# A change to a kernel

A Trainium2 kernel in raw Bass. Each change is traced through the code before it is run; then its result is given, and at the end why.

## The inputs

From the reference program:

~~~python
D_MODEL = 1024
BATCH = 1
SEQ = 1024
DEPTH = 1
CHUNK = 64
N_MEM = 256
EPS = 1e-6
NEG = -1e30
A_HEADS = 8
A_KV_HEADS = 2
A_HEAD_DIM = 64
A_WINDOW = 128
A_WIN_CHUNKS = A_WINDOW // CHUNK
A_WIDTH = A_HEADS * A_HEAD_DIM
B_HEADS = 4
B_QK_DIM = 64
B_V_DIM = 2 * B_QK_DIM
B_WIDTH = B_HEADS * B_V_DIM
B_QBLOCK = 128
M_HEADS = 4
M_HEAD_DIM = 128
M_WIDTH = M_HEADS * M_HEAD_DIM
MIX_WIDTH = A_WIDTH + B_WIDTH + M_WIDTH
IN_SIZES = [
    A_WIDTH,
    A_KV_HEADS * A_HEAD_DIM,
    A_KV_HEADS * A_HEAD_DIM,
    A_WIDTH,
    2 * B_HEADS * B_QK_DIM,
    2 * B_HEADS * B_QK_DIM,
    B_WIDTH,
    B_WIDTH,
    M_WIDTH,
    M_WIDTH,
]
IN_COLS = int(sum(IN_SIZES))
IN_SPLITS = [int(v) for v in np.cumsum(IN_SIZES)[:-1]]
kernel_name = "hybrid_swa_sink_diffattn_memxattn_block"
_drawn_inputs = setup_inputs
def setup_inputs(seed: int = 0) -> dict:
    key = jax.random.key(seed)
    ks = jax.random.split(key, 16)
    f32 = jnp.float32
    x = jax.random.normal(ks[0], (BATCH, SEQ, D_MODEL), f32)
    mem = jax.random.normal(ks[1], (BATCH, N_MEM, D_MODEL), f32)
    w_in = jax.random.normal(ks[2], (DEPTH, D_MODEL, IN_COLS), f32) * D_MODEL ** -0.5
    g_norm = 1.0 + 0.02 * jax.random.normal(ks[3], (DEPTH, D_MODEL), f32)
    a_sinks = 0.5 * jax.random.normal(ks[4], (DEPTH, A_HEADS), f32)
    b_lambda_q1 = 0.1 * jax.random.normal(ks[5], (DEPTH, B_QK_DIM), f32)
    b_lambda_k1 = 0.1 * jax.random.normal(ks[6], (DEPTH, B_QK_DIM), f32)
    b_lambda_q2 = 0.1 * jax.random.normal(ks[7], (DEPTH, B_QK_DIM), f32)
    b_lambda_k2 = 0.1 * jax.random.normal(ks[8], (DEPTH, B_QK_DIM), f32)
    b_subln_g = 1.0 + 0.02 * jax.random.normal(ks[9], (DEPTH, B_V_DIM), f32)
    g_mem = 1.0 + 0.02 * jax.random.normal(ks[10], (DEPTH, D_MODEL), f32)
    w_mem_kv = jax.random.normal(ks[11], (DEPTH, D_MODEL, 2 * M_WIDTH), f32) * D_MODEL ** -0.5
    w_out = jax.random.normal(ks[12], (DEPTH, MIX_WIDTH, D_MODEL), f32) * MIX_WIDTH ** -0.5
    g_final = 1.0 + 0.02 * jax.random.normal(ks[13], (D_MODEL,), f32)
    return {"x": x, "mem": mem, "w_in": w_in, "g_norm": g_norm, "a_sinks": a_sinks,
            "b_lambda_q1": b_lambda_q1, "b_lambda_k1": b_lambda_k1,
            "b_lambda_q2": b_lambda_q2, "b_lambda_k2": b_lambda_k2,
            "b_subln_g": b_subln_g, "g_mem": g_mem, "w_mem_kv": w_mem_kv,
            "w_out": w_out, "g_final": g_final}
def setup_inputs(seed=0):
    import zlib
    import numpy as np
    out = dict(_drawn_inputs(seed))
    spreads = {}
    factors = {'g_norm': 5.28,
     'a_sinks': 8.0,
     'b_lambda_q1': 8.0,
     'b_lambda_q2': 3.511,
     'b_lambda_k2': 5.393,
     'b_subln_g': 8.0,
     'g_mem': 8.0,
     'g_final': 2.741}
    for name, (base, spread) in spreads.items():
        noise = np.random.default_rng([zlib.crc32(name.encode()), seed]).standard_normal(out[name].shape)
        drawn = base * np.exp(spread * noise) if base else spread * noise
        out[name] = __import__('jax').numpy.asarray(drawn.astype(out[name].dtype))
    for name, factor in factors.items():
        out[name] = (out[name] * factor).astype(out[name].dtype)
    return out
~~~

## The kernel

This version passes the check below. Parts that the changes do not touch are left out, as marked.

~~~python
import concourse.bass as bass
from concourse import mybir
from contextlib import ExitStack
from math import prod
F32 = mybir.dt.float32
F32R = mybir.dt.float32r
ALU = mybir.AluOpType
ACT = mybir.ActivationFunctionType
AX = mybir.AxisListType
P = 128
SEQ, D, MEM = 1024, 1024, 256
KT = D // P
ST = SEQ // P
HALF = 512
EPS = 1e-6
CHUNK = 64
HEADS = 4
# ... lines 18 to 25 left out
TILES = [("bk", BK, True), ("bq", BQ, True), ("bv", BV, False), ("aq", AQ, True),
         ("ag", AG, True), ("mq", MQ, False), ("mg", MG, False), ("bg", BG, False)]
NT = len(TILES)
BUSY = (14, 2, 2)
PRE_TILES = 10
# ... lines 31 to 37 stand in the diff
    (2, 1, 1): [("b_combine", 1)],
    (2, 1, 3): [("b_spread", 0, 0)],
    (3, 0, 0): [("b_scores", 2, 0)],
    (3, 0, 1): [("b_scores", 3, 0), ("b_combine", 2)],
# ... lines 42 to 124 left out
S_RING, T_RING, PT_RING = 3, 2, 2
assert NS % S_RING == 0 and NTB % T_RING == 0 and NPT % PT_RING == 0 and PRE_T % T_RING == 0
NMIX = len(PT_MIX)
def build(nc, x, mem, w_in, g_norm, a_sinks, lq1, lk1, lq2, lk2, subln_g, g_mem, w_mem_kv, w_out,
# ... lines 129 to 134 left out
    w_mem_v = w_mem_kv.rearrange("l (k p) n -> p (l k) n", p=P)
# ... lines 136 to 148 left out
    with ctx:
        def sem(name):
            return ctx.enter_context(nc.semaphore(name))
        place[0] += 96
        w_raw = sb("w_raw", [P, 2, KT * P])
        w_hi = sb("w_hi", [P, 2, KT * P], F32R)
        w_lo = sb("w_lo", [P, 2, KT * P], F32R)
# ... lines 156 to 158 left out
        ident = sb("ident", [P, P])
# ... lines 160 to 187 left out
        x_hi = sb("x_hi", [P, KT, SEQ], F32R)
# ... lines 189 to 192 left out
        mk_raw = sb("mk_raw", [P, HEADS, MEM])
        mv_raw = sb("mv_raw", [P, HEADS, 2, P])
# ... lines 195 to 201 left out
        a_v = sb("a_v", [P, 2 * ST, P])
# ... lines 203 to 213 left out
        mem_hi = q_b[:, :, :].rearrange("p a n -> p (a n)").rearrange("p (k n) -> p k n", k=KT)
        mem_lo = k_b[:, :, :].rearrange("p a n -> p (a n)").rearrange("p (k n) -> p k n", k=KT)
        mem_raw = [sb_over(f"mem_raw{n}", [P, D], begins["p_hi"] + n * D * 4, begins["mk_raw"]) for n in range(2)]
        mv_t = gates["m"]
# ... lines 218 to 221 left out
        row_stats = m_probs[:, :, :].rearrange("p a n -> p (a n)").rearrange("p (t n) -> p t n", n=8)
        mem_spread, mem_rstd = a_probs[:, 0:2, :], a_probs[:, 2:4, :].rearrange("p a n -> p (a n)")
        gain_picks = mv_t.rearrange("p (k n) -> p k n", n=P)
        gain_rows = a_band[:, 0, :]
        raw_w = [w_raw[:, n, :].rearrange("p (k n) -> p k n", k=KT) for n in range(2)]
        a_v_raw = sb_over("a_v_raw", [P, 2, KT, P], begins["a_v"], begins["a_band"])
        x_raw_hi = sb_over("x_raw_hi", [P, KT, SEQ], begins["x_hi"], begins["x_lo"])
        x_raw_lo = sb_over("x_raw_lo", [P, KT, SEQ], begins["x_lo"], begins["logits"])
        raw_w += [a_v_raw[:, n, :, :] for n in range(2)]
        raw_w += [t[:, :, SEQ - (2 - n) * P:SEQ - (1 - n) * P] for t in (x_raw_hi, x_raw_lo) for n in range(2)]
        raw_w += raw_w[0:2]
        av_t = b_out
# ... lines 234 to 237 left out
        wo_begins += [begins["x_hi"] + n * WO for n in range(2 * KT * SEQ * 4 // WO)]
# ... lines 239 to 244 left out
        spread_end = begins["mk_raw"] + 2 * HEADS * MEM * 4
        mix_raw = [sb_over("mix_raw0", [P, SPILL_TILES, P], spread_end - MIX_RAW, spread_end),
                   sb_over("mix_raw1", [P, SPILL_TILES, P], begins["b_bias"], main_end)]
        mix_hi = [sb_over("mix_hi0", [P, MIX_TILES, P], begins["v_hi"], begins["x_hi"], F32R),
# ... lines 249 to 258 left out
        assert main_end <= nc.sbuf_usable_end, main_end
        acc = ctx.enter_context(nc.psum_tensor("acc", [P, 2, HALF], F32))
        score = ctx.enter_context(nc.psum_tensor("score", [P, S_RING, HALF], F32))
        trans = ctx.enter_context(nc.psum_tensor("trans", [P, T_RING, HALF], F32))
# ... lines 263 to 269 stand in the diff
        w_hi_done = sem("w_hi_done")
        w_lo_done = sem("w_lo_done")
        mem_full = [sem("mem_full0"), sem("mem_full1")]
        rows_full = [sem(f"rows_full{t}") for t in range(ST)]
        mem_w_full = [sem(f"mem_w_full{n}") for n in range(2, MEM_TILES)]
# ... lines 275 to 290 left out
        w_lo_half = sem("w_lo_half")
        acc_full = sem("acc_full")
        acc_part = sem("acc_part")
        acc_free = sem("acc_free")
        t_full = sem("t_full")
        t_hi = sem("t_hi")
        t_free = sem("t_free")
# ... lines 298 to 356 left out
        def at(number, h, per_turn, before=0):
# ... lines 358 to 361 left out
        def _(sp):
            def load_tile(view, slot, cols, split):
                dst = w_raw[:, slot, :].rearrange("p (k n) -> p k n", k=KT)
                if split is not None:
                    for c in range(2):
                        sp.dma_start(dst[:, :, c * DK:(c + 1) * DK], view[:, :, bass.ds(cols + c * split, DK)])\
                          .then_inc(raw_full[slot], 16)
                else:
                    for c in range(2):
# ... lines 371 to 381 stand in the diff
            sp.dma_start(mem_raw[1][:, :], mem_rows[:, 1, :]).then_inc(mem_full[1], 16)
            sp.wait_ge(gain_zeroed, 1)
            for n, g in enumerate((g_norm, g_mem)):
                sp.dma_start(gain_rows[n * KT:(n + 1) * KT, :], g.rearrange("l (k p) -> (l k) p", p=P))\
# ... lines 386 to 393 left out
            for par, col in enumerate((AV, AK)):
                sp.wait_ge(w_lo_done, 1 + par)
                load_tile(w_in_v, par, col, None)
# ... lines 397 to 402 left out
            for w in range(2):
                sp.wait_ge(w_lo_done, PRE_TILES - 1 + w)
                load_tile(w_in_v, w, TILES[w][1], 4 * DK)
            def load_head_tile(w, h):
                name, col, two = TILES[w % NT]
                step = DK if two else P
                sp.wait_ge(w_lo_done, at(w - 2, h, NT, PRE_TILES))
                load_tile(w_in_v, w % 2, h * step + (col + (step if w >= NT else 0)), 4 * DK if two else None)
            def spill(g, h):
# ... lines 412 to 415 left out
                sp.dma_start(mixed_v[:, bass.ds(h * 3 + "abm".index(g), 1), :],
                             gates[g][:, :].rearrange("p (a n) -> p a n", a=1)).then_inc(spilled[g], 16)
            with sp.Fori(0, HEADS - 1) as h:
# ... lines 419 to 436 left out
            def load_mix(par, t):
                sp.dma_start(mix_raw[par][:, :, :], mixed_v[:, :, bass.ds(t * P, P)]).then_inc(mix_full[par], 16)
            def load_residual(par, t):
                sp.dma_start(x_res[:, par:par + 1, :], x_rows[:, bass.ds(t, 1), :]).then_inc(res_full[par], 16)
            H = HEADS - 1
            sp.wait_ge(w_lo_done, n_tiles - 1)
# ... lines 443 to 445 left out
            sp.wait_ge(mkv_lo, 2 * HEADS)
# ... lines 447 to 450 left out
            sp.wait_ge(s_free_dve, len(S_BY_DVE) * HEADS)
            load_mix(1, 1)
            sp.wait_ge(s_full, NS * HEADS)
            load_wo(3)
            sp.wait_ge(acc_full, PRE_ACC + 2 * NT * HEADS)
            for j in range(4, MIX_TILES):
                load_wo(j)
            sp.wait_ge(t_free, PRE_T + NTB * HEADS)
            sp.wait_ge(pt_done, NMIX * HEADS)
            sp.wait_ge(a_mixed, 4 * HEADS)
# ... lines 461 to 486 left out
        def _(act):
            def take_w_hi(slot):
                for s in range(2):
                    cols = slice(s * HALF, (s + 1) * HALF)
                    act.activation(w_hi[:, slot, cols], w_raw[:, slot, cols], ACT.Copy).then_inc(w_hi_done, 1)
            def w_hi_half(n, s):
                slot = n % 2
                if s == 0:
# ... lines 495 to 500 left out
                    if n >= 2:
                        act.wait_ge(acc_full, n - 1 if n < PRE_TILES else n + 1)
                ks = slice(s * KT // 2, (s + 1) * KT // 2)
                act.activation(w_hi[:, slot, s * HALF:(s + 1) * HALF].rearrange("p (k n) -> p k n", n=P),
                               raw_w[n if n < PRE_TILES else slot][:, ks, :], ACT.Copy).then_inc(w_hi_done, 1)
# ... lines 506 to 508 left out
            def row_squares(raw, t, full):
                act.wait_ge(full, 16)
# ... lines 511 to 519 left out
            def mem_bank_hi(b):
                if b == 0:
                    act.wait_ge(gain_made, 1)
                act.wait_ge(t_full, b + 1)
# ... lines 524 to 528 left out
            def x_bank_hi(pair, b):
                if pair == 3 and b == 0:
                    act.wait_ge(w_lo_done, MEM_TILES)
                n = 4 + 4 * pair + b
                act.wait_ge(t_full, n + 1)
                act.activation(x_hi[:, 2 * b:2 * b + 2, pair * 2 * P:(pair + 1) * 2 * P],
                               pre_t[n].rearrange("p (k n) -> p k n", k=2), ACT.Copy).then_inc(t_hi, 1)
# ... lines 536 to 588 left out
            def mix_hi_part(par, js, full):
                act.wait_ge(mix_full[par], full)
                act.activation(mix_hi[par][:, js, :], mix_raw[par][:, js, :], ACT.Copy).then_inc(mix_hi_done, 1)
            def gates_hi_part(par, t):
                act.activation(mix_hi[par][:, SPILL_TILES:MIX_TILES, :], gate_rows[:, :, bass.ds(t * P, P)], ACT.Copy)\
                   .then_inc(mix_hi_done, 1)
            def wo_hi_part(j):
                act.wait_ge(wo_full[j - 1], 16 if j % 3 else 32)
# ... lines 597 to 603 stand in the diff
                       .then_inc(mkv_hi, 1)
                    act.activation(mv_hi[:, :, :].rearrange("p a n -> p (a n)"),
                                   mv_raw[:, bass.ds(h, 1), :, :].rearrange("p h a n -> p (h a n)"), ACT.Copy)\
                       .then_inc(mkv_hi, 1)
                def weights(w):
                    slot = w % 2
                    act.wait_ge(raw_full[slot], raw_at(w, h))
                    act.wait_ge(acc_full, at(2 * w - 3, h, 2 * NT, PRE_ACC))
                    take_w_hi(slot)
                def evacuate(w, s):
                    name = TILES[w][0]
                    cols = slice(s * HALF, (s + 1) * HALF)
                    if name in ("bv", "aq"):
                        return
                    act.wait_ge(acc_full, at(2 * w + s, h, 2 * NT, PRE_ACC))
                    if name == "bk":
                        for c in range(2):
                            for half in range(2):
                                act.activation(k_b[half * DK:(half + 1) * DK, c, cols],
                                               acc[c * DK:(c + 1) * DK, s, :], ACT.Copy).then_inc(acc_part, 1)
                    elif name == "bq":
                        for c in range(2):
                            act.activation(q_b[c * DK:(c + 1) * DK, c, cols], acc[c * DK:(c + 1) * DK, s, :],
                                           ACT.Copy, scale=QK_SCALE).then_inc(acc_part, 1)
                    elif name == "mq":
                        act.wait_ge(s_full, at(S_AT[("b", 7, 1, 1)], h, NS))
                        act.activation(q_m_hi[:, cols], acc[:, s, :], ACT.Copy).then_inc(acc_part, 1)
                    else:
                        g = name[0]
                        act.wait_ge(spilled[g], h * 16)
                        act.activation(gates[g][:, cols], acc[:, s, :], ACT.Tanh, scale=0.5).then_inc(acc_part, 1)
# ... lines 635 to 644 left out
                def take_hi(step, out, n=HALF):
                    bank = T_AT[step] % T_RING
                    act.wait_ge(t_full, at(T_AT[step], h, NTB, PRE_T))
                    act.activation(out, trans[:, bank, 0:n], ACT.Copy).then_inc(t_hi, 1)
# ... lines 649 to 652 left out
                def p_slot_free(n):
                    if n < PT_RING:
                        act.wait_ge(pt_done, h * NMIX)
                        act.wait_ge(t_full, h * NTB + PRE_T)
# ... lines 657 to 660 left out
                    else:
                        act.wait_ge(t_full, at(T_AT[last], h, NTB, PRE_T))
# ... lines 663 to 667 left out
                def m_norm(m):
                    act.wait_ge(m_neg_made, at(m, h, 4))
                    bank = S_AT[("m", m)] % S_RING
                    if m > 0:
                        act.wait_ge(t_full, at(T_AT[("m_spread", m - 1)], h, NTB, PRE_T))
                    else:
                        act.wait_ge(t_full, h * NTB + PRE_T)
# ... lines 675 to 690 left out
                def b_finish(s):
                    cols = slice(s * HALF, (s + 1) * HALF)
                    act.wait_ge(t_free, at(T_AT[("b_squares", s)], h, NTB, PRE_T))
                    act.activation(inv_rms[:, cols], inv_rms[:, cols], ACT.Sqrt).then_inc(rms_made, 1)
                for s in order:
# ... lines 696 to 715 left out
                    elif s[0] == "mix_first":
                        act.wait_ge(pt_done, at(PT_MIX[("b_spread", 3, 3)], h, NMIX))
                        act.wait_ge(t_full, at(T_AT[("b_spread", 3, 3)], h, NTB, PRE_T))
# ... lines 719 to 721 left out
                    elif s[0] == "mix_gates":
                        act.wait_ge(o_free, NO * HEADS)
                        act.wait_ge(b_gated, 2 * HEADS)
# ... lines 725 to 749 left out
        def _(pool):
            pool.memset(gain_rows, 0.0).then_inc(gain_zeroed, 1)
            pool.memset(eps, EPS).then_inc(const_made, 1)
            pool.memset(ident[:, :], 0.0).then_inc(mask_made, 1)
# ... lines 754 to 756 left out
            pool.memset(a_k[:, 0:CHUNK], 0.0).then_inc(const_made, 1)
# ... lines 758 to 761 left out
            def split_lo(slot, n):
# ... lines 763 to 767 left out
                last.then_inc(w_lo_done, 1)
            pool.memset(av_t[:, 0:CHUNK], 0.0).then_inc(const_made, 1)
            def pre_lo_half(n, s):
                pool.wait_ge(w_hi_done, 2 * n + s + 1)
                cols = slice(s * HALF, (s + 1) * HALF)
                ks = slice(s * KT // 2, (s + 1) * KT // 2)
# ... lines 774 to 776 left out
            for n in range(PRE_TILES):
                if n > 0:
                    pre_lo_half(n, 0).then_inc(w_lo_half, 1)
                pre_lo_half(n, 1).then_inc(w_lo_done, 1)
# ... lines 781 to 790 left out
            def head(h, order):
# ... lines 792 to 811 left out
                def a_norm(m):
                    pool.wait_ge(a_inv_made, at(m, h, 4))
                    if m > 0:
                        pool.wait_ge(t_full, at(T_AT[("a_spread", m - 1)], h, NTB, PRE_T))
                    else:
                        pool.wait_ge(t_full, h * NTB + PRE_T)
# ... lines 818 to 820 left out
                def b_squares(s):
# ... lines 822 to 824 left out
                    pool.wait_ge(t_full, at(T_AT[("b_spread", 3, 3)], h, NTB, PRE_T))
# ... lines 826 to 831 left out
                for s in order:
# ... lines 833 to 844 left out
                    elif s[0] == "mix_first":
                        if s[1] == 1:
                            pool.wait_ge(t_full, at(T_AT[("b_squares", 1)], h, NTB, PRE_T))
# ... lines 848 to 863 left out
        def _(dve):
# ... lines 865 to 879 left out
            dve.tensor_copy(gain_cols[:, :], acc[:, 0, 0:2 * KT]).then_inc(gain_made, 1)
# ... lines 881 to 883 left out
            def pair_rstd(pair):
                for t in (2 * pair, 2 * pair + 1):
# ... lines 886 to 888 left out
                    dve.tensor_scalar(mean1, ssq1, 1.0 / D, EPS, ALU.mult, ALU.add).then_inc(rows_inv, 1)
# ... lines 890 to 893 left out
                    dve.tensor_scalar(newton1, mean1, inv1, inv1, ALU.mult, ALU.mult).then_inc(rows_inv, 1)
                    dve.wait_ge(rows_inv, t * 5 + 3)
                    dve.tensor_scalar(by1, newton1, -0.5, 1.5, ALU.mult, ALU.add).then_inc(rows_inv, 1)
                    dve.wait_ge(rows_inv, t * 5 + 4)
                    last = dve.tensor_scalar(fine1, by1, inv1, None, ALU.mult)
                    last.then_inc(rows_inv, 1)
                dve.wait_ge(rows_inv, pair * 10 + 10)
            def normalise(pair):
# ... lines 902 to 904 left out
                for n in range(2):
                    row = x_raw[2 * pair + n]
                    for s in range(2):
                        cols = slice(s * HALF, (s + 1) * HALF)
                        last = dve.scalar_tensor_tensor(out=row[:, cols], in0=row[:, cols],
                                                        scalar=row_stats[:, 2 * pair + n + 2, 6:7],
                                                        in1=gain_spread[s], op0=ALU.mult, op1=ALU.mult)
                last.then_inc(rows_done, 1)
            def mem_bank_lo(b):
                dve.wait_ge(t_hi, b + 1)
                for j in range(2):
                    k = 2 * b + j
                    last = dve.scalar_tensor_tensor(out=mem_lo[:, k, :], in0=pre_t[b][:, j * MEM:(j + 1) * MEM],
                                                    scalar=gain_cols[:, KT + k:KT + k + 1],
                                                    in1=mem_hi[:, k, :].bitcast(F32), op0=ALU.mult,
                                                    op1=ALU.subtract)
                last.then_inc(t_free, 1)
            def x_bank_lo(pair, b):
                out = slice(2 * b, 2 * b + 2), slice(pair * 2 * P, (pair + 1) * 2 * P)
                if pair == 3 and b == 0:
                    dve.wait_ge(w_lo_done, MEM_TILES)
                n = 4 + 4 * pair + b
                dve.wait_ge(t_hi, n + 1)
                dve.tensor_tensor(x_lo[:, out[0], out[1]], pre_t[n].rearrange("p (k n) -> p k n", k=2),
# ... lines 929 to 940 stand in the diff
            dve.tensor_tensor(w_lo[:, 0, 0:HALF], w_raw[:, 0, 0:HALF], w_hi[:, 0, 0:HALF].bitcast(F32), ALU.subtract)\
               .then_inc(w_lo_first, 1)
            for b in range(1, 4):
                mem_bank_lo(b)
            pair_rstd(0)
            dve.wait_ge(mem_rstd_turned, 1)
            dve.tensor_copy(mem_rstd, trans[:, 0, 0:MEM]).then_inc(mem_rstd_made, 1)
            dve.wait_ge(mem_rstd_made, 1)
            for n in range(3):
# ... lines 950 to 966 stand in the diff
            normalise(3)
            shared_half(0, 0)
            for b in range(4):
# ... lines 970 to 975 left out
            dve.wait_ge(consts_full, 96)
            table(dve.tensor_tensor(lam_prod, lam_in[:, 0:4:2, :], lam_in[:, 1:4:2, :], ALU.mult))
            table(dve.reduce_sum(lam_sums, lam_prod, AX.X))
# ... lines 979 to 988 stand in the diff
            table(dve.tensor_scalar(subln, subln, 0.5 * (1.0 - LAM_INIT), None, ALU.mult))
            table(dve.tensor_scalar(a_bias[:, 1, :, :], a_bias[:, 1, :, :], 2.0 ** -4, None, ALU.mult))
            masks = [b_bias[0:CHUNK, SEQ - P + CHUNK:SEQ + P], b_bias[CHUNK:P, SEQ:SEQ + P],
                     a_bias[0:CHUNK, :, 0, 0:CHUNK]]
            for m in masks:
                table(dve.memset(m, MASKED))
# ... lines 995 to 1002 stand in the diff
                dve.tensor_tensor(wo[j - 1][:, 1, :], wo_raw[j - 1][:, :], wo[j - 1][:, 0, :].bitcast(F32),
                                  ALU.subtract).then_inc(wo_lo_done, 1)
            def mix_mid_part(par):
                dve.wait_ge(pt_done, NMIX * HEADS)
                dve.wait_ge(t_full, PRE_T + NTB * HEADS)
# ... lines 1008 to 1010 left out
            def head(h, order):
                def start():
                    dve.wait_ge(s_free_dve, h * len(S_BY_DVE))
                    dve.tensor_scalar(b_bias[:, :], b_bias[:, :], 0.25, None, ALU.mult).then_inc(bias_made, 1)
                    dve.tensor_scalar(a_bias[:, :, :, :], a_bias[:, :, :, :], 0.5, None, ALU.mult)\
# ... lines 1016 to 1025 left out
                def evacuate(w, s):
                    name = TILES[w][0]
                    cols = slice(s * HALF, (s + 1) * HALF)
# ... lines 1029 to 1032 left out
                    else:
                        dve.wait_ge(acc_full, at(2 * w + s, h, 2 * NT, PRE_ACC))
                    if name == "bk":
                        for c in range(2):
                            ps = slice(c * DK, (c + 1) * DK)
                            last = dve.tensor_tensor(k_lo[ps, c, cols], acc[ps, s, :], k_b[ps, c, cols].bitcast(F32),
                                                     ALU.subtract)
                    elif name == "bq":
                        for c in range(2):
                            ps = slice(c * DK, (c + 1) * DK)
                            po = slice((1 - c) * DK, (2 - c) * DK)
                            last = dve.scalar_tensor_tensor(out=q_b[po, c, cols], in0=acc[ps, s, :], scalar=QK_SCALE,
# ... lines 1045 to 1057 left out
                    last.then_inc(acc_free, 1)
                def b_scores(i, p):
                    if p == 0 and i >= 2:
                        g = i // 2 - 1
                        dve.wait_ge(t_full, at(T_AT[("b_spread", g, g)], h, NTB, PRE_T))
                    elif p == 0:
                        dve.wait_ge(t_full, h * NTB + PRE_T)
# ... lines 1065 to 1085 left out
                def b_combine(i):
# ... lines 1087 to 1092 left out
                    dve.scalar_tensor_tensor(out=logits[:, i % 2, 0, 0:width], in0=logits[:, i % 2, 0, 0:width],
                                             scalar=b_inv[:, k:k + 1], in1=logits[:, i % 2, 1, 0:width],
                                             op0=ALU.mult, op1=ALU.add).then_inc(b_ready, 1)
                def take_lo(step, out, hi, n=HALF):
                    dve.wait_ge(t_hi, at(T_SPLIT[step], h, len(T_SPLIT), 20))
                    dve.tensor_tensor(out, trans[:, T_AT[step] % T_RING, 0:n], hi.bitcast(F32), ALU.subtract)\
                       .then_inc(t_free, 1)
                def gate(g, m):
# ... lines 1101 to 1106 left out
                    dve.wait_ge(acc_free, at(2 * w + m // 2, h, 2 * NT, PRE_ACC))
# ... lines 1108 to 1110 left out
                def b_take(g):
                    if g == 0:
                        dve.wait_ge(t_full, at(T_AT[("v_spread", 1)], h, NTB, PRE_T))
                    dve.wait_ge(pt_done, at(PT_MIX[("b_spread", g, g)], h, NMIX))
                    dve.tensor_copy(b_out[:, g * MEM:(g + 1) * MEM], mixo[:, 0:MEM]).then_inc(o_free, 1)
                def m_scores(m):
# ... lines 1117 to 1122 left out
                    dve.tensor_scalar(m_neg, m_max, -M_SCALE, None, ALU.mult).then_inc(m_neg_made, 1)
# ... lines 1124 to 1126 left out
                def a_scores(m):
# ... lines 1128 to 1145 left out
                    dve.tensor_scalar(a_neg, a_top, -1.0, None, ALU.mult).then_inc(a_neg_made, 1)
# ... lines 1147 to 1153 left out
                def a_spread(m):
                    step = ("a_spread", m)
                    dve.wait_ge(t_full, at(T_AT[step], h, NTB, PRE_T))
                    dve.wait_ge(a_mixed, at(m - 1, h, 4) if m else h * 4)
                    dve.tensor_copy(a_pt[:, :, :].rearrange("p a n -> p (a n)"), trans[:, T_AT[step] % T_RING, :])\
                       .then_inc(t_free, 1)
                def b_squares(s):
                    cols = slice(s * HALF, (s + 1) * HALF)
                    step = ("b_squares", s)
                    dve.wait_ge(t_full, at(T_AT[step], h, NTB, PRE_T))
                    dve.tensor_scalar(inv_rms[:, cols], trans[:, T_AT[step] % T_RING, :], 1.0 / P, EPS,
                                      ALU.mult, ALU.add).then_inc(t_free, 1)
# ... lines 1166 to 1172 left out
                def b_gate():
                    for s in range(2):
                        cols = slice(s * HALF, (s + 1) * HALF)
                        dve.wait_ge(b_normed, at(s, h, 2))
                        dve.wait_ge(acc_free, at(2 * (NT - 1) + s, h, 2 * NT, PRE_ACC))
# ... lines 1178 to 1180 left out
                for s in order:
# ... lines 1182 to 1189 left out
                    elif s[0] == "v_spread":
                        half = s[1]
# ... lines 1192 to 1225 left out
            def finish(par, z):
                dve.wait_ge(res_full[par], z * 16 + 16)
                dve.wait_ge(stored[par], z * 32)
                halves = [slice(s * HALF, (s + 1) * HALF) for s in range(2)]
                for s, cols in enumerate(halves):
# ... lines 1231 to 1233 left out
                    if s == 1:
                        dve.wait_ge(y_sqd, z * 4 + (2 * par + 1))
                        dve.tensor_scalar(ssq[:, par:par + 1], y_ssq[:, 2 * par:2 * par + 1], 1.0 / D, EPS, ALU.mult,
                                          ALU.add).then_inc(y_bias_made, 1)
                    dve.wait_ge(y_added[par], z * 2 + (s + 1))
                    dve.tensor_tensor(y_gain[:, cols], y_row[:, par, cols], g_fin[:, cols], ALU.mult)\
# ... lines 1240 to 1244 left out
                for cols in halves:
                    dve.tensor_scalar(y_row[:, par, cols], y_gain[:, cols], rstd[:, par:par + 1], None, ALU.mult)\
# ... lines 1247 to 1252 left out
        def _(pe):
            def product(out, a_hi, a_lo, b_hi, b_lo, start, stop):
                pe.matmul(out, a_hi, b_hi, start=start, stop=False, skip_group_check=True)
                pe.matmul(out, a_hi, b_lo, start=False, stop=False, skip_group_check=True)
                return pe.matmul(out, a_lo, b_hi, start=False, stop=stop, skip_group_check=True)
            def spread_mem(par, b):
                for j in range(2):
                    k = 2 * b + j
                    last = pe.transpose(pre_t[b][:, (2 * j + par) * P:(2 * j + par + 1) * P],
                                        mem_raw[par][:, k * P:(k + 1) * P], ident[:, :])
                return last
            def spread_rows(pair, b):
                if b == 0:
                    pe.wait_ge(rows_done, pair + 1)
                n = 4 + 4 * pair + b
                if n == 4:
# ... lines 1269 to 1275 stand in the diff
                        last = pe.transpose(pre_t[n][:, (2 * j + par) * P:(2 * j + par + 1) * P],
                                            x_raw[2 * pair + par][:, k * P:(k + 1) * P], ident[:, :])
                last.then_inc(t_full, 1)
            def keep_busy(n):
                for _ in range(n):
                    pe.transpose(acc[:, 1, 0:P], ident[:, :], ident[:, :])
            def keep_busy_wide(n):
                flat = k_lo[:, :, :].rearrange("p c n -> p (c n)")
                pe.wait_ge(zeros_made, 1)
                for _ in range(n):
# ... lines 1286 to 1293 stand in the diff
                    if k == KT // 2:
                        pe.wait_ge(w_lo_done, n + 1)
# ... lines 1296 to 1303 stand in the diff
            pe.wait_ge(mem_full[0], 16)
            for b in range(4):
                spread_mem(0, b)
            keep_busy_wide(BUSY[1])
            pe.wait_ge(gain_full, 32)
            pe.transpose(acc[:, 0, 0:P], gain_rows, ident[:, :]).then_inc(gain_turned, 1)
            pe.wait_ge(mem_full[1], 16)
            for b in range(4):
                spread_mem(1, b).then_inc(t_full, 1)
            pe.wait_ge(gain_picked, 1)
            for k in range(KT):
                last = pe.matmul(gain_spread[k // 4][:, (k % 4) * P:(k % 4 + 1) * P], gain_picks[:, k, :], gain_rows,
                                 start=True, stop=True, skip_group_check=True)
# ... lines 1317 to 1323 stand in the diff
                        last = pe.transpose(trans[:, 0, par * P:(par + 1) * P], mem_spread[:, par, :], ident[:, :])
                    last.then_inc(mem_rstd_turned, 1)
                if n >= 4:
                    pair, half = divmod(n - 4, 2)
                    for b in range(2 * half, 2 * half + 2):
                        spread_rows(pair, b)
            def project(w, s, k):
                tile = slice(k * P, (k + 1) * P)
                cols = slice(s * HALF, (s + 1) * HALF)
                return product(acc[:, s, :], w_hi[:, w % 2, tile], w_lo[:, w % 2, tile], x_hi[:, k, cols],
                               x_lo[:, k, cols], k == 0, k == KT - 1)
            def shared_half(n, s, ks):
                for k in ks:
                    if s == 0 and k == 0:
                        pe.wait_ge(w_lo_half, n)
# ... lines 1339 to 1358 stand in the diff
            shared_half(8, 0, range(KT))
            for b in range(2):
                spread_rows(2, b)
            shared_half(9, 0, first)
            for b in range(2, 4):
                spread_rows(2, b)
            shared_half(9, 0, (4, 5))
            for b in range(2):
                spread_rows(3, b)
            shared_half(9, 0, (6, 7))
# ... lines 1369 to 1380 stand in the diff
                spread_shared(v)
            shared_half(9, 1, first)
            shared_half(9, 1, rest)
            pe.wait_ge(acc_free, 11)
            for v in range(2, 4):
                spread_shared(v)
            def head(h, order):
# ... lines 1388 to 1399 left out
                def t_bank(step):
                    n = T_AT[step]
                    pe.wait_ge(t_free, at(n - T_RING, h, NTB, PRE_T))
                    return trans[:, n % T_RING, :]
                def o_bank(key):
                    n = O_AT[key]
                    pe.wait_ge(o_free, at(n - 1, h, NO) if n else h * NO)
                    return mixo[:, 0:MEM]
                def project_quarter(w, s, q):
                    if q == 0:
                        if s == 0:
                            pe.wait_ge(w_lo_done, at(w, h, NT, PRE_TILES))
                        pe.wait_ge(acc_free, at(2 * w + s - 2, h, 2 * NT, PRE_ACC))
                    for k in (2 * q, 2 * q + 1):
                        last = project(w, s, k)
                    if q == 3:
                        last.then_inc(acc_full, 1)
                def b_scores(i, p):
                    if i == 0:
                        pe.wait_ge(acc_free, at(3, h, 2 * NT, PRE_ACC))
# ... lines 1420 to 1427 left out
                def v_spread(half):
                    if half == 0:
                        pe.wait_ge(acc_free, at(5, h, 2 * NT, PRE_ACC))
# ... lines 1431 to 1434 left out
                    last.then_inc(t_full, 1)
                def b_spread(g, u):
# ... lines 1437 to 1442 left out
                    last.then_inc(t_full, 1)
                def p_slot(step):
                    pe.wait_ge(t_free, at(T_AT[step], h, NTB, PRE_T))
                    return PT_AT[step] % PT_RING
                def b_mix(g, u):
                    if g == 0:
                        pe.wait_ge(t_free, at(T_AT[("v_spread", 1)], h, NTB, PRE_T))
# ... lines 1450 to 1457 left out
                def m_scores(m):
                    if m == 0:
                        pe.wait_ge(acc_free, at(11, h, 2 * NT, PRE_ACC))
# ... lines 1461 to 1467 left out
                def m_spread(m):
# ... lines 1469 to 1474 left out
                    last.then_inc(t_full, 1)
# ... lines 1476 to 1483 left out
                def a_scores(m):
                    if m == 0:
                        pe.wait_ge(acc_free, at(7, h, 2 * NT, PRE_ACC))
# ... lines 1487 to 1496 left out
                def a_spread(m):
# ... lines 1498 to 1501 left out
                    last.then_inc(t_full, 1)
                def a_mix(m):
                    out = o_bank(("a_mix", m))
                    pe.wait_ge(t_free, at(T_AT[("a_spread", m)], h, NTB, PRE_T))
# ... lines 1506 to 1514 left out
                def b_squares(s):
# ... lines 1516 to 1519 left out
                    pe.matmul(out, ones[:, :], p_lo[:, slot, :], start=False, stop=True, skip_group_check=True)\
                      .then_inc(t_full, 1)
# ... lines 1522 to 1555 left out
            def w_out_ready(j):
                if j == 0:
                    pe.wait_ge(w_lo_done, PRE_TILES + NT * HEADS + 1)
# ... lines 1559 to 1562 left out
            pe.wait_ge(t_free, PRE_T + NTB * HEADS)
            pe.wait_ge(s_free_dve, len(S_BY_DVE) * HEADS)
            pe.wait_ge(s_free_act, len(S_BY_ACT) * HEADS)
# ... lines 1566 to 1605 left out
~~~

## The check

Each version is built for the chip and then run in the instruction-level simulator with its race detector on. The run must end, and the outputs must be finite and agree with the reference within bounds. A version can fail by a data race, a semaphore race, a deadlock, NaN or inf, wrong values, a read of memory that it has not written, or a refusal by the build. The simulator fills memory that was never written with NaN and refuses most reads of bytes that still belong to an earlier tile.

## Change 1, to the kernel above

~~~diff
--- before.py
+++ after.py
@@ -31,7 +31,7 @@
 MEM_TILES = 8
 PRE_RAW = 4
 PRE_ACC = 12
-PRE_T = 26
+PRE_T = 24
 BETWEEN = {
     (2, 0, 2): [("b_scores", 0, 0)],
     (2, 0, 3): [("b_scores", 1, 0), ("b_combine", 0)],
@@ -263,7 +263,8 @@
         mixo = ctx.enter_context(nc.psum_tensor("mixo", [P, HALF], F32))
         y_acc = [score[:, 0, :], score[:, 1, :], trans[:, 0, :], trans[:, 1, :]]
         t_banks = [trans[:, 0, :], trans[:, 1, :], score[:, 1, :], score[:, 2, :]]
-        pre_t = t_banks + [trans[:, n % 2, :] for n in range(4, 12)] + [t_banks[n % 4] for n in range(12, PRE_T)]
+        x_banks = [trans[:, 0, :], trans[:, 1, :], acc[:, 0, :], acc[:, 1, :]]
+        pre_t = t_banks + [trans[:, n % 2, :] for n in range(4, 12)] + [x_banks[n % 4] for n in range(12, 20)] + 2 * t_banks[0:2]
         pre_acc = [acc[:, 0, :], acc[:, 1, :], score[:, 1, :], score[:, 2, :]]
         gain_spread = [score[:, 0, :], mixo[:, :]]
         raw_full = [sem("raw_full0"), sem("raw_full1")]
@@ -371,11 +372,14 @@
                         ks = slice(c * KT // 2, (c + 1) * KT // 2)
                         sp.dma_start(dst[:, ks, :], view[:, ks, bass.ds(cols, P)]).then_inc(raw_full[slot], 16)
             def load_mem_tile(n):
-                col = (n // 2) * P + (n % 2) * 4 * P
                 full = raw_full[n] if n < 2 else mem_w_full[n - 2]
                 for c in range(2):
                     ks = slice(c * KT // 2, (c + 1) * KT // 2)
-                    sp.dma_start(raw_w[n][:, ks, :], w_mem_v[:, ks, bass.ds(col, P)]).then_inc(full, 16)
+                    if n < HEADS:
+                        src = w_mem_v[:, ks, bass.ds(n * P, P)]
+                    else:
+                        src = w_mem_v[:, 2 * (n - HEADS) + c, HEADS * P:2 * HEADS * P].rearrange("p (q n) -> p q n", n=P)
+                    sp.dma_start(raw_w[n][:, ks, :], src).then_inc(full, 16)
             def load_row(t):
                 sp.dma_start(x_raw[t], x_rows[:, t, :]).then_inc(rows_full[t], 16)
             sp.dma_start(mem_raw[0][:, :], mem_rows[:, 0, :]).then_inc(mem_full[0], 16)
@@ -597,7 +601,7 @@
                 act.activation(wo[j - 1][:, 0, :], wo_raw[j - 1][:, :], ACT.Copy).then_inc(wo_hi_done, 1)
             def head(h, order):
                 def start():
-                    act.wait_ge(t_free, 22)
+                    act.wait_ge(acc_free, 8)
                     act.wait_ge(s_full, h * NS)
                     act.wait_ge(pt_done, h * NMIX)
                     act.activation(mk_hi[:, :], mk_raw[:, bass.ds(h, 1), :].rearrange("p a n -> p (a n)"), ACT.Copy)\
@@ -929,12 +933,19 @@
                                   x_hi[:, out[0], out[1]].bitcast(F32), ALU.subtract).then_inc(t_free, 1)
             def mem_tile(n):
                 dve.wait_ge(acc_full, n + 1)
-                out = mk_raw[:, n // 2, :] if n % 2 == 0 else mv_t[:, (n // 2) * MEM:(n // 2 + 1) * MEM]
-                dve.tensor_tensor(out, pre_acc[n % 4][:, 0:MEM], mem_rstd, ALU.mult).then_inc(acc_free, 1)
+                dve.tensor_tensor(mk_raw[:, n, :], pre_acc[n][:, 0:MEM], mem_rstd, ALU.mult).then_inc(acc_free, 1)
+            def mem_values():
+                dve.wait_ge(acc_full, MEM_TILES)
+                for r in range(2):
+                    for half in range(2):
+                        dve.tensor_scalar(mv_raw[:, 2 * half:2 * half + 2, r, :],
+                                          pre_acc[r][:, half * MEM:(half + 1) * MEM]
+                                          .rearrange("p (h n) -> p h n", h=2), row_stats[:, r, 6:7], None, ALU.mult)\
+                           .then_inc(acc_free, 1)
             def shared_half(n, s):
                 dve.wait_ge(acc_full, MEM_TILES + 2 * s + n + 1)
                 out = (av_t, a_k)[n][:, CHUNK + s * HALF:CHUNK + (s + 1) * HALF]
-                dve.tensor_copy(out, acc[:, n, :]).then_inc(acc_free, 1)
+                dve.tensor_copy(out, pre_acc[2 + n]).then_inc(acc_free, 1)
             dve.wait_ge(gain_made, 1)
             mem_bank_lo(0)
             dve.wait_ge(w_hi_done, 1)
@@ -950,17 +961,14 @@
                 mem_tile(n)
             normalise(0)
             mem_tile(3)
-            mem_tile(4)
             for b in range(2):
                 x_bank_lo(0, b)
             normalise(1)
-            mem_tile(5)
             for b in range(2, 4):
                 x_bank_lo(0, b)
-            mem_tile(6)
             for b in range(2):
                 x_bank_lo(1, b)
-            mem_tile(7)
+            mem_values()
             for b in range(2, 4):
                 x_bank_lo(1, b)
             normalise(2)
@@ -979,10 +987,6 @@
             for i in range(2):
                 table(dve.tensor_copy(sinks.rearrange("p (t g i) -> p t g i", t=4, g=2)[:, :, :, i],
                                       sink_in.rearrange("p (g t) -> p t g", g=2)))
-            for v in range(2):
-                dve.wait_ge(t_full, 21 + v)
-                dve.tensor_copy(mv_raw[:, 2 * v:2 * v + 2, :, :].rearrange("p h a n -> p (h a n)"), pre_t[20 + v])\
-                   .then_inc(t_free, 1)
             dve.wait_ge(lam_exp, 1)
             table(dve.tensor_tensor(neg_lam, lam_exps[:, 1:2], lam_exps[:, 0:1], ALU.subtract))
             table(dve.tensor_scalar(neg_lam, neg_lam, -LAM_INIT, None, ALU.add))
@@ -995,8 +999,8 @@
             for v in range(4):
                 if v in (0, 2):
                     shared_half(v // 2, 1)
-                dve.wait_ge(t_full, 23 + v)
-                dve.tensor_copy(a_v[:, 4 * v:4 * v + 4, :].rearrange("p c n -> p (c n)"), pre_t[22 + v])\
+                dve.wait_ge(t_full, 21 + v)
+                dve.tensor_copy(a_v[:, 4 * v:4 * v + 4, :].rearrange("p c n -> p (c n)"), pre_t[20 + v])\
                    .then_inc(t_free, 1)
             def wo_lo_part(j):
                 dve.wait_ge(wo_hi_done, j)
@@ -1269,7 +1273,7 @@
                     pe.wait_ge(mem_rstd_made, 1)
                 pe.wait_ge(t_free, n - 1 if n < 14 else n - 3)
                 if n in (14, 15):
-                    pe.wait_ge(acc_free, n - 7)
+                    pe.wait_ge(acc_free, 2 * n - 22)
                 for j in range(2):
                     k = 2 * b + j
                     for par in range(2):
@@ -1286,8 +1290,6 @@
                     pe.matmul(acc[:, 1, :], flat[:, 0:P], flat[:, HALF:2 * HALF], start=True, stop=True,
                               skip_group_check=True)
             def mem_tile(n):
-                if n >= 4:
-                    pe.wait_ge(acc_free, n - 3)
                 for k in range(KT):
                     if k == 0:
                         pe.wait_ge(*((w_lo_half, n) if n else (w_lo_first, 1)))
@@ -1296,8 +1298,22 @@
                     if n == 0 and k % 2 == 0:
                         pe.wait_ge(t_free, k // 2 + 1)
                     w = slice(k * P, (k + 1) * P)
-                    last = product(pre_acc[n % 4][:, 0:MEM], w_hi[:, n % 2, w], w_lo[:, n % 2, w], mem_hi[:, k, :],
+                    last = product(pre_acc[n][:, 0:MEM], w_hi[:, n % 2, w], w_lo[:, n % 2, w], mem_hi[:, k, :],
                                    mem_lo[:, k, :], k == 0, k == KT - 1)
+                last.then_inc(acc_full, 1)
+            def mem_value_tile(n):
+                for k, r in [(k, r) for k in range(2) for r in range(2)]:
+                    if (k, r) == (0, 0):
+                        pe.wait_ge(w_lo_half, n)
+                    if (k, r) == (1, 0):
+                        pe.wait_ge(w_lo_done, n + 1)
+                    if n == HEADS and k == 0:
+                        pe.wait_ge(acc_free, 1 + r)
+                    w = slice(k * HALF, (k + 1) * HALF)
+                    rows = slice(r * P, (r + 1) * P)
+                    kt = 2 * (n - HEADS) + k
+                    last = product(pre_acc[r], mem_hi[:, kt, rows], mem_lo[:, kt, rows], w_hi[:, n % 2, w],
+                                   w_lo[:, n % 2, w], kt == 0, kt == KT - 1)
                 last.then_inc(acc_full, 1)
             pe.wait_ge(const_made, 2)
             keep_busy(BUSY[0])
@@ -1317,7 +1333,10 @@
             last.then_inc(gain_spread_made, 1)
             keep_busy_wide(BUSY[2])
             for n in range(MEM_TILES):
-                mem_tile(n)
+                if n < HEADS:
+                    mem_tile(n)
+                else:
+                    mem_value_tile(n)
                 if n == 1:
                     pe.wait_ge(mem_spread_made, 1)
                     for par in range(2):
@@ -1339,20 +1358,20 @@
                     if s == 0 and k == KT // 2:
                         pe.wait_ge(w_lo_done, n + 1)
                     if k == 0:
-                        pe.wait_ge(acc_free, n - 3 if s == 0 else n + 1)
+                        pe.wait_ge(acc_free, n - 5 if s == 0 else n + 1)
                     if n == 8 and k % 2 == 0:
                         pe.wait_ge(t_free, 4 + 4 * (2 * s + 1) + k // 2 + 1)
                     cols = slice(s * HALF, (s + 1) * HALF)
                     tile = slice(k * P, (k + 1) * P)
-                    last = product(acc[:, n - 8, :], w_hi[:, n % 2, tile], w_lo[:, n % 2, tile], x_hi[:, k, cols],
+                    last = product(pre_acc[n - 6], w_hi[:, n % 2, tile], w_lo[:, n % 2, tile], x_hi[:, k, cols],
                                    x_lo[:, k, cols], k == 0, k == KT - 1)
                 if ks[-1] == KT - 1:
                     last.then_inc(acc_full, 1)
             def spread_shared(v):
-                pe.wait_ge(t_free, 19 + v)
+                pe.wait_ge(t_free, (17 if v < 2 else 19) + v)
                 for b in range(4):
                     c = 4 * v + b
-                    last = pe.transpose(pre_t[22 + v][:, b * P:(b + 1) * P], av_t[:, c * CHUNK:c * CHUNK + P],
+                    last = pe.transpose(pre_t[20 + v][:, b * P:(b + 1) * P], av_t[:, c * CHUNK:c * CHUNK + P],
                                         ident[:, :])
                 last.then_inc(t_full, 1)
             first, rest = range(0, KT // 2), range(KT // 2, KT)
@@ -1369,12 +1388,6 @@
             for b in range(2, 4):
                 spread_rows(3, b)
             shared_half(8, 1, first)
-            for v in range(2):
-                pe.wait_ge(t_free, 17 + v)
-                for b in range(4):
-                    last = pe.transpose(pre_t[20 + v][:, b * P:(b + 1) * P],
-                                        mv_t[:, (4 * v + b) * P:(4 * v + b + 1) * P], ident[:, :])
-                last.then_inc(t_full, 1)
             shared_half(8, 1, rest)
             pe.wait_ge(const_made, 6)
             for v in range(2):
~~~

### Trace

1. Hunks in order, no judgement.
 - `PRE_T` goes from 26 to 24 (base count of `t_full`/`t_free`).
 - `pre_t`: entries 12–19 use trans0, trans1, acc0, acc1; 20–23 use trans0, trans1 twice.
 - `load_mem_tile`: tiles 0–3 load key columns per head; tiles 4–7 load two k-blocks of 512 value columns.
 - ACT `start`: `t_free, 22` becomes `acc_free, 8`.
 - DVE `mem_tile` writes `mk_raw[:, n, :]`; new `mem_values` writes `mv_raw`; `shared_half` reads `pre_acc[2 + n]`.
 - DVE order: tiles 4–7 removed, `mem_values()` placed where `mem_tile(7)` was; the `mv_raw` copies from `pre_t[20 + v]` removed; the `a_v` copies are renumbered.
 - PE: `spread_rows` wait for n = 14, 15; `mem_tile` loses its `acc_free` wait; new `mem_value_tile`; the shared product moves to `pre_acc[n - 6]`; `spread_shared` renumbered; `mv_t` transposes removed.

2. List and load shapes. `pre_t` has 4 + 8 + 8 + 4 = 24 entries, and 24 % `T_RING` = 0. For n = 4, c = 1 the source is `w_mem_v[:, 1, 512:1024]`, viewed as [P, 4, 128]; the target `raw_w[4][:, 4:8, :]` is [P, 4, 128]. Tile 7, c = 1 gives k-block 7, the last. Each tile still issues two DMAs of 16 on its own semaphore, so the consumers' counts are unchanged.

3. Do the halves reach the matmul under the right k? ACT writes `w_hi[:, slot, s*HALF:...]` from `raw_w[n][:, ks, :]`, so half s holds k-block 2(n-4)+s. PE takes `w = slice(k * HALF, ...)` and `kt = 2 * (n - HEADS) + k`, with `mem_hi[:, kt, rows]`. They agree. Stationary is [128, 128], moving [128, 512], output one 2 KiB bank: within the limits that the Trainium skill's TensorE page gives. `product` forms hi·hi, hi·lo and lo·hi for either operand order.

4. Accumulation. Bank acc0 (r = 0) and acc1 (r = 1) each start at kt = 0 (n = 4, k = 0) and stop at kt = 7 (n = 7, k = 1). Between them come transposes 4–11, which go to trans0 and trans1. The skill's PSUM page has `first_mm` clear only its own bank, so two open groups in two banks do not disturb each other.

5. Waits of `mem_value_tile`. `w_lo_half` is incremented for n > 0, so value n covers the first half; `w_lo_done` n+1 covers the second. Is acc0 or acc1 overwritten before keys 0 and 1 are taken? At n = 4, k = 0, `acc_free` 1 + r gives 1 and 2, after `mem_tile(0)` and `mem_tile(1)` on DVE. Tiles 0–3 use four distinct banks, so the dropped `acc_free` wait had nothing left to protect; score1 and score2 were last `pre_t[2]` and `[3]`, and tile 0 waits `t_free` up to 4. Slot reuse by ACT is held by `acc_full` n - 1, still incremented once per tile.

6. `mem_values`. It waits `acc_full` 8. `row_stats[:, r, 6:7]`: `pair_rstd(0)` runs for t = 0, 1, and `normalise` addresses x rows at +2, so 0 and 1 are the memory rows. `pair_rstd` ends with `dve.wait_ge(rows_inv, pair * 10 + 10)`, so the scalar is visible on the same engine. Column 6 is the one `normalise` uses. Gain is already in the memory operand (`gain_cols` in `mem_bank_lo`).
 Layout: column h*128 + d of bank r goes to `mv_raw[:, h, r, d]`. The old transposes gave block 4v + b to head 2v + b//2, half b%2: the same.

7. Counts. `acc_free`: 4 keys, 4 from `mem_values`, 4 shared, total 12 = `PRE_ACC`. `acc_full`: 8 + 4 = 12. `t_full`/`t_free`: 4 + 16 + 4 = 24. `t_hi` stays 20, the base in `take_lo`.

8. Reuse of acc by x banks. n = 14 (acc0) waits `acc_free` 6, both r = 0 reads; n = 15 waits 8, both r = 1 reads. n = 16 (trans0) needs `pre_t[12]` released: `t_free` 13 = n - 3. n = 17 waits 14; n = 18 needs 14 released, waits 15; n = 19 waits 16. For n = 12, 13 the wait 11, 12 covers banks 10 and 11. All closed.

9. Shared tiles in score1 and score2. s = 0: `acc_free` 3 for n = 8 and 4 for n = 9, the reads of key tiles 2 and 3. s = 1: 9 and 10, the reads by `shared_half(0,0)` and `(1,0)`. Could the head's scores overwrite score1 or score2 too soon? `b_scores` at i = 0 waits on `acc_free` for entry 3 of the head above 12, past both final shared reads.
 Could the first projection overwrite acc0 or acc1 while banks 18, 19 are being read? `spread_shared(3)` on PE waits `t_free` 22 before the head, so 19 and 20 are past.

10. `spread_shared`. v = 0, 1 wait 17, 18, the releases of `pre_t[16]` and `[17]`. v = 2, 3 wait 21, 22, the releases of `pre_t[20]` and `[21]`. v = 0, 1 read `av_t` up to column 7*64 + 128 = 576 = CHUNK + 512, written by `shared_half(0,0)`, which `acc_free` 9 covers. v = 2, 3 follow `acc_free` 11. DVE waits `t_full` 21 + v for entry 20 + v. The head's step 0 waits 23 for trans0, last `pre_t[22]`; correct.

11. Deadlock. PE tile 4 needs `acc_free` 2, met by DVE before `normalise(0)`. Transposes 6, 7 need `t_free` 5, 6 (`x_bank_lo(0, 0..1)`); 8 needs `rows_done` 2 (`normalise(1)`) and `t_free` 7, both before `mem_values` on DVE. Tile 7 comes after transpose 9 and before 10, so `acc_full` 8 arrives without any later DVE work; the old `mem_tile(7)` waited for that value at the same place. `x_bank_lo(1, 2..3)` follows, then shared 8 needs `t_free` 9 to 12. n = 14, 15 need only `t_free` 11, 12. At the end, `shared_half(1,1)` needs `acc_full` 12, which PE issues before its `acc_free` 11 wait. No cycle.

12. ACT `start`. `acc_free` 8 follows all `mk_raw` and `mv_raw` writes, so the reads are ordered. It no longer implies that `x_bank_lo` is done, but ACT has already consumed all x banks before the head; where `mk_hi` and `mv_hi` lie is left out. `mv_raw` is also written earlier than before. It has its own `sb` allocation, and `mem_raw` is bounded by `begins["mk_raw"]`. The placement of `x_raw` is in left-out lines, so an overlap there cannot be excluded; `mix_raw0` on this area is late.

13. Weighing. No printed line yields a fault. The riskiest new access is transpose 14/15 into acc0/acc1 over the value sums, closed by `pe.wait_ge(acc_free, 2 * n - 22)`, giving 6 and 8. The remaining doubt is the unseen overlays with the earlier `mv_raw` write. The forecast is a pass.

Verdict before the run: it passes the check (chance of passing: 83 in 100).

### Result

The version passed the check. It also gave the right result on a Trainium2 chip.

## Why change 1 passed

A near version failed with a data race:

~~~text
PsumBankConflict: PSUM bank conflict (core 0): DVE READ(acc) and the earlier PE WRITE(acc) both use PSUM bank 0, partitions 0-31, and nothing orders them: the earlier instruction is PE instruction #381 and engine DVE is only synchronized with PE instructions through #361.
Prior Instruction I-3530 :  PE Matmult out=[dt.float32@acc_set:[[1024, 128], [1, 512]]] in=[dt.float32r@x_hi_65_set+5120:[[8192, 128], [1, 512]], dt.float32r@w_hi_50_set+640:[[2048, 128], [1, 128]]] start_tensor_calc=False stop_tensor_calc=False tile_size=(128, 128) tile_position=(0, 0) 
[cut]
~~~

From that version to this one:

~~~diff
--- before.py
+++ after.py
@@ -265,5 +265,5 @@
         t_banks = [trans[:, 0, :], trans[:, 1, :], score[:, 1, :], score[:, 2, :]]
         x_banks = [trans[:, 0, :], trans[:, 1, :], acc[:, 0, :], acc[:, 1, :]]
-        pre_t = t_banks + [trans[:, n % 2, :] for n in range(4, 12)] + [x_banks[n % 4] for n in range(12, PRE_T)]
+        pre_t = t_banks + [trans[:, n % 2, :] for n in range(4, 12)] + [x_banks[n % 4] for n in range(12, 20)] + 2 * t_banks[0:2]
         pre_acc = [acc[:, 0, :], acc[:, 1, :], score[:, 1, :], score[:, 2, :]]
         gain_spread = [score[:, 0, :], mixo[:, :]]
@@ -1369,5 +1369,5 @@
                     last.then_inc(acc_full, 1)
             def spread_shared(v):
-                pe.wait_ge(t_free, 17 + v)
+                pe.wait_ge(t_free, (17 if v < 2 else 19) + v)
                 for b in range(4):
                     c = 4 * v + b
~~~

A place easily broken is the bank of the last two `a_v` spreads. In the near version `x_banks[n % 4]` ran to `PRE_T`, so `pre_t[22]` and `pre_t[23]` were acc0 and acc1. DVE copies `pre_t[20 + v]` out after `t_full`, while PE goes straight into the head, whose first projection also writes acc0.

The message names a PE matmul into `acc`, bank 0, from `x_hi` offset 5120 and `w_hi` offset 640. That is k = 5, columns 0, weight slot 0: `project_quarter` for w = 0, s = 0. Its printed waits are on `w_lo_done` and `acc_free`; the copy increments `t_free`, and neither awaited count comes from behind the copy, so they do not order it. The message does not name the DVE read, but its numbers fit the copy of `pre_t[22]`. With waits not counted, the 20 instructions from #361 to #381 are the four transposes of `spread_shared(3)`, the 15 matmuls for k = 0 to 4 and this one, so #361 is the last transpose of `spread_shared(2)`, which that copy waits for.

This version ends the list with `2 * t_banks[0:2]`, so entries 20 to 23 stay in trans. Entries 22 and 23 then follow 20 and 21, and `(17 if v < 2 else 19) + v` waits 21 and 22, their releases. The old `17 + v` would give 19 and 20, too early for trans (not run). Entries 18 and 19 still use acc0 and acc1, but the wait for 22 precedes the head and covers their releases, 19 and 20.

The trace in hindsight. Steps 9 and 10 decided it: the wait for `t_free` 22 precedes the head, and the last spreads lie in trans with waits 21 and 22.

Step 4 is false: "Between them come transposes 4–11". Only 4 to 9 fall before tile 7 ends the sums; 10 and 11 follow it, as step 11 says.

Step 11 is false: "n = 14, 15 need only `t_free` 11, 12". They also wait `acc_free` 6 and 8, as step 8 says.

Step 10's head wait of 23 rests on `at`, whose body is left out. Step 12's doubt about overlays with the earlier `mv_raw` write rested on left-out lines; the run raised no fault there. Step 13 ranked transposes 14 and 15 riskiest, whereas the conflict reported for the near version is at entry 22.

To carry over. When a rotating list of PSUM banks is renumbered, check for its last entries that a wait that covers their releases precedes the bank's next user, and that each refill wait counts the release of that bank's previous entry.
